# A change to a kernel

A Trainium2 kernel in raw Bass for eight cores. Each change is traced through the code before it is run; then its result is given, and at the end why.

## The inputs

From the reference program:

~~~python
D_MODEL = 1024
BATCH = 16
SEQ = 2048
DEPTH = 1
RET_HEADS = 4
RET_DK = 128
RET_DV = 256
RET_CHUNK = 128
NSA_HEADS = 8
NSA_KV_GROUPS = 2
NSA_GROUP_HEADS = NSA_HEADS // NSA_KV_GROUPS
NSA_DK = 64
CMP_BLOCK = 32
CMP_STRIDE = 16
CMP_HIDDEN = 256
SEL_BLOCK = 64
SEL_TOPK = 8
WINDOW = 512
D_FF = 2816
CONV_W = 3
EPS = 1e-6
NEG = -1e30
FORCE = 1e9
IN_SIZES = (RET_HEADS * RET_DK, RET_HEADS * RET_DK, RET_HEADS * RET_DV, RET_HEADS * RET_DV,
            NSA_HEADS * NSA_DK,
            NSA_KV_GROUPS * NSA_DK, NSA_KV_GROUPS * NSA_DK, NSA_KV_GROUPS * NSA_DK,
            NSA_KV_GROUPS * NSA_DK, NSA_KV_GROUPS * NSA_DK, NSA_KV_GROUPS * NSA_DK,
            3 * NSA_HEADS, D_MODEL, D_MODEL)
N_IN = sum(IN_SIZES)
def setup_inputs(seed: int = 0) -> dict:
    key = jax.random.key(seed)
    ks = jax.random.split(key, 24)
    f32 = jnp.float32
    def nrm(k, shape, fan_in):
        return jax.random.normal(k, shape, f32) * (fan_in ** -0.5)
    def gain(k, shape):
        return 1.0 + 0.01 * jax.random.normal(k, shape, f32)
    L = DEPTH
    return {
        "x": jax.random.normal(ks[0], (BATCH, SEQ, D_MODEL), f32),
        "norm_mix": gain(ks[1], (L, D_MODEL)),
        "w_in": nrm(ks[2], (L, D_MODEL, N_IN), D_MODEL),
        "ret_gn_g": gain(ks[3], (L, RET_HEADS * RET_DV)),
        "cmp_pos_k": 0.02 * jax.random.normal(ks[4], (L, CMP_BLOCK, NSA_DK), f32),
        "cmp_w1_k": nrm(ks[5], (L, CMP_BLOCK * NSA_DK, CMP_HIDDEN), CMP_BLOCK * NSA_DK),
        "cmp_b1_k": 0.01 * jax.random.normal(ks[6], (L, CMP_HIDDEN), f32),
        "cmp_w2_k": nrm(ks[7], (L, CMP_HIDDEN, NSA_DK), CMP_HIDDEN),
        "cmp_pos_v": 0.02 * jax.random.normal(ks[8], (L, CMP_BLOCK, NSA_DK), f32),
        "cmp_w1_v": nrm(ks[9], (L, CMP_BLOCK * NSA_DK, CMP_HIDDEN), CMP_BLOCK * NSA_DK),
        "cmp_b1_v": 0.01 * jax.random.normal(ks[10], (L, CMP_HIDDEN), f32),
        "cmp_w2_v": nrm(ks[11], (L, CMP_HIDDEN, NSA_DK), CMP_HIDDEN),
        "w_ret_o": nrm(ks[12], (L, RET_HEADS * RET_DV, D_MODEL), RET_HEADS * RET_DV),
        "w_nsa_o": nrm(ks[13], (L, NSA_HEADS * NSA_DK, D_MODEL), NSA_HEADS * NSA_DK),
        "w_out": nrm(ks[14], (L, D_MODEL, D_MODEL), D_MODEL),
        "norm_ffn": gain(ks[15], (L, D_MODEL)),
        "w_up": nrm(ks[16], (L, D_MODEL, 2 * D_FF), D_MODEL),
        "conv_w": nrm(ks[17], (L, CONV_W, D_FF), CONV_W),
        "conv_b": 0.01 * jax.random.normal(ks[18], (L, D_FF), f32),
        "w_down": nrm(ks[19], (L, D_FF, D_MODEL), D_FF),
        "norm_final": gain(ks[20], (D_MODEL,)),
    }
~~~

## The kernel

This version passes the check below. Parts that the changes do not touch are left out, as marked.

~~~python
import contextlib
import numpy as np
import ml_dtypes
import concourse.bass as bass
import concourse.mybir as mybir
from concourse.bass_utils import run_bass_kernel_spmd
F32 = mybir.dt.float32
BF16 = mybir.dt.bfloat16
ALU = mybir.AluOpType
AF = mybir.ActivationFunctionType
AXX = mybir.AxisListType.X
S_LEN = 2048
D = 1024
DFF = 2816
NFC = DFF // 128
# ... lines 16 to 19 left out
TT = 256
NSEQ = 2
NTOK = NSEQ * S_LEN
NTL = NTOK // TT
TPS = S_LEN // TT
class Lane:
    def __init__(self, eng, own=None):
# ... lines 27 to 30 left out
    def wait_ge(self, sem, value):
        if value > self.seen.get(sem.name, 0):
            self.seen[sem.name] = value
            self.e.wait_ge(sem, value)
# ... lines 35 to 38 left out
def ordinals(order, *kinds):
    out = {}
    for lab in order:
        if lab[0] in kinds:
            out[lab] = len(out) + 1
    return out
def running(order, kinds, of):
    out = [0]
    for lab in order:
        if lab[0] in kinds:
            out.append(out[-1] + of.get(lab[0], 0))
    return out
def make_consts():
    c = {}
    bf = ml_dtypes.bfloat16
# ... lines 54 to 74 left out
    c["c_qaug"] = qaug.reshape(2 * 4, 4 * S_LEN).astype(bf)
    kaug = np.stack([t // 128, t % 128, np.ones(S_LEN), np.ones(S_LEN)]).astype(np.float64)
    c["c_kaug"] = kaug.astype(bf)
    pc = 16 * np.arange(127) + 31
    caug = np.stack([pc // 128, pc % 128, np.ones(127), np.ones(127)]).astype(np.float64)
    c["c_caug"] = caug.astype(bf)
# ... lines 81 to 87 stand in the diff
    cur = tt // 64
    jj = np.arange(32)
    force = (jj[None, None, :] == 0) | (jj[None, None, :] == cur[:, :, None]) | (jj[None, None, :] == cur[:, :, None] - 1)
    fut = jj[None, None, :] > cur[:, :, None]
    Bm = 1e9 * force - 1e9 * fut
    c["c_impB"] = np.ascontiguousarray(Bm.transpose(1, 0, 2).reshape(128, 16 * 32)).astype(bf)
    cs = 16 * np.arange(127)
    js = 64 * np.arange(32)
    ovl = ((cs[:, None] < js[None, :] + 64) & (cs[:, None] + 32 > js[None, :])).astype(f)
    c["c_ovl"] = np.concatenate([np.full((127, 1), 2.0, f), ovl], axis=1).astype(bf)
    return c
class Prog:
# ... lines 100 to 103 left out
    def din(self, name, shape, dt=F32):
        self.in_names.append(name)
        return self.nc.dram_tensor(name, list(shape), dt, kind="ExternalInput").ap()
    def sb(self, name, shape, dt):
        self.uid += 1
        return self.st.enter_context(self.nc.sbuf_tensor(f"s{self.uid}_{name}", list(shape), dt))
    def sem(self, name):
        return self.sst.enter_context(self.nc.semaphore(name))
    def build(self):
# ... lines 113 to 131 left out
        self.cd = {}
# ... lines 133 to 139 left out
        self.hT_scr = nc.dram_tensor("hT_scr", [128, 8, NTOK], BF16, kind="Internal").ap()
        self.wup_scr = nc.dram_tensor("wup_scr", [NFC, 128, 2048], BF16, kind="Internal").ap()
# ... lines 142 to 146 left out
        self.wgb_scr = nc.dram_tensor("wgb_scr", [128, 8192], BF16, kind="Internal").ap()
        self.wout_scr = nc.dram_tensor("wout_scr", [128, 8192], BF16, kind="Internal").ap()
        self.vs_scr = nc.dram_tensor("vs_scr", [128, NTOK // 128, 130], BF16, kind="Internal").ap()
        self.vw_scr = nc.dram_tensor("vw_scr", [128, NTOK // 128, 130], BF16, kind="Internal").ap()
        with contextlib.ExitStack() as st, contextlib.ExitStack() as sst:
            self.st, self.sst = st, sst
            self.banks = [st.enter_context(nc.psum_tensor(f"psf{i}", [128, 512], F32)) for i in range(7)]
# ... lines 154 to 167 left out
            self.s_wf = [self.sem(f"wf{j}") for j in range(22)]
# ... lines 169 to 192 left out
        self.xn = [self.sb(f"xn{i}", [128, D], BF16) for i in range(n)]
# ... lines 194 to 218 left out
    def pass_a(self):
        nc = self.nc
        ident, psb, banks = self.ident, self.psb, self.banks
        xt, xn, ss, junk, mhalf = self.xt, self.xn, self.ss, self.junk, self.mhalf
        lg = np.log1p(-np.exp2(-5.0 - np.arange(4, dtype=np.float64)))
        decay = [float(np.exp(lg[h] * 128)) for h in range(4)]
        gen = banks[0:3]
# ... lines 226 to 235 left out
        hTs = [self.sb(f"hTA{b}", [128, 8, TT], BF16) for b in range(2)]
# ... lines 237 to 247 left out
        maT = self.sb("maT", [128, 8, TT], BF16)
# ... lines 249 to 251 left out
        on = self.sb("on4", [128, D], F32)
# ... lines 253 to 260 left out
        def project(t):
            out = [("tr", t, 0), ("tr", t, 1)]
            out += [("q", t, 0), ("k", t, 0), ("q", t, 1), ("k", t, 1)]
            out += [("v", t, 0, 0), ("v", t, 0, 1), ("zt", t, 0), ("g", t, 0, 0), ("g", t, 0, 1)]
            out += [("v", t, 1, 0), ("v", t, 1, 1), ("zt", t, 1), ("g", t, 1, 0), ("g", t, 1, 1)]
            return out
        order = [("sq", k // 2, k % 2) for k in range(4)]
        halves = [project(t) for t in range(2)]
        for t in range(2):
            order += [("xn", t, 0), ("xn", t, 1)] + halves[t][0:6]
        for half in halves:
            order += half[6:9] + half[11:14]
        for half in halves:
            order += half[9:11] + half[14:16]
        for t in range(NTL):
            fill = []
# ... lines 277 to 288 stand in the diff
            core = []
            for c in range(2):
                core += [("inner", t, c), ("mix", t, c), ("kv", t, c, 0), ("kv", t, c, 1), ("norm", t, c)]
            n = 0
            for i, lab in enumerate(core):
                order.append(lab)
                upto = ((i + 1) * len(fill) + len(core) - 1) // len(core)
                order += fill[n:upto]
                n = max(n, upto)
        t = NTL - 1
# ... lines 299 to 316 left out
        s_gen, s_ga, s_gd = self.sem("r_gen"), self.sem("r_ga"), self.sem("r_gd")
# ... lines 318 to 323 left out
        s_st, s_h, s_kv = self.sem("r_st"), [self.sem(f"r_h{i}") for i in range(2)], [self.sem(f"r_kv{i}") for i in range(2)]
        def pe_body(eng):
            pe = Lane(eng)
            def gen_bank(lab):
                i = gi[lab]
                if i > 3:
                    pe.wait_ge(s_ga, gen_act[i - 3])
                    pe.wait_ge(s_gd, gen_dve[i - 3])
# ... lines 332 to 338 left out
            for lab in order:
# ... lines 340 to 376 left out
                elif kind in ("ga", "ya"):
                    cc = lab[2]
# ... lines 379 to 473 left out
        def act_body(eng):
            act = Lane(eng, s_act)
            for lab in order:
# ... lines 477 to 510 left out
                elif kind == "ga":
                    cc = lab[2]
# ... lines 513 to 556 left out
        def dve_body(eng):
# ... lines 558 to 565 left out
            for lab in order:
# ... lines 567 to 649 left out
                elif kind == "ya":
                    cc = lab[2]
# ... lines 652 to 708 left out
        def sp_body(eng):
            sp = Lane(eng)
# ... lines 711 to 775 left out
    def b_order(self):
# ... lines 777 to 780 left out
        order, fin, free = [], {}, {"SP": 0.0, "PE": 0.0, "ACT": 0.0, "DVE": 0.0, "POOL": 0.0}
        waiting = []
# ... lines 783 to 799 left out
        def ready_at(item):
            lab, us, follow, group, others = item
# ... lines 802 to 808 left out
        def take(item):
            lab, us, follow, group, others = item
# ... lines 811 to 819 left out
        def run(main, begin, end):
# ... lines 821 to 823 left out
            while any(s for k in kinds for s in k):
# ... lines 825 to 836 left out
                else:
                    nxt = [max([0.0] + [fin[f] for f in w[3]]) for w in waiting if all(f in fin for f in w[3])]
# ... lines 839 to 846 left out
        def pairs_of(n):
            out = []
            for p in self.pairs[n]:
# ... lines 850 to 855 left out
                prev = [("X",) + self.plist[m - 3]] if m >= 3 else []
# ... lines 857 to 889 left out
        def group(name, pieces, us, follow, engine, ev, ev_us, more=()):
            out = []
            for i in range(pieces):
                lab = name + (i,)
                last = i == pieces - 1
                others = [(ev, engine, ev_us, [lab])] + list(more) if last else []
                out.append((lab, us, follow if i == 0 else [], (name, ev), others))
            return out
        def prologue(n):
            q = []
            for rr in range(2):
                ev = self.qev(n, rr)
                q += group(("q", n, rr), 2, 0.87, [], "ACT" if ev[0] == "qea" else "DVE", ev, 1.3)
            out = [q]
            for sub in range(2):
                k = (n, sub)
                old = (n, 0) if sub else (n - 1, 1)
                two = (n - 1, sub)
                s = []
                for g in range(2):
                    ring = [("c_po",) + two + (0,)] if n else []
                    s += group(("c_score",) + k + (g,), 1, 0.22, [self.qev(n, 0), self.qev(n, 1)] + ring, "ACT", ("c_exp",) + k + (g,), 0.6,
                               [(("c_mask",) + k, "DVE", 0.75, [("c_exp",) + k + (0,), ("c_exp",) + k + (1,)])] if g else [])
                s += group(("c_pi",) + k, 1, 0.3, [("c_mask",) + k], "DVE", ("c_imp",) + k, 1.0)
                s += group(("c_po",) + k, 1, 0.3, [("c_mask",) + k], "DVE", ("c_o",) + k, 1.0,
                           [(("c_top",) + k, "DVE", 2.0, [("c_imp",) + k, ("c_o",) + k])])
# ... lines 916 to 936 stand in the diff
        run([], prologue(0), [])
        for n in range(NTL):
            waiting.append((("ldm", n), "SP", 0.0, [("wo", n - 1, 1, 1, 1)] if n >= 1 else []))
            for sub in range(2):
                waiting.append((("ldx", n, sub), "SP", 0.0, [("woev", n - 1, sub, 0), ("woev", n - 1, sub, 1)] if n >= 1 else []))
            if n >= 1 and n + 1 < NTL:
# ... lines 943 to 951 stand in the diff
        return order
    def pass_b(self):
# ... lines 954 to 956 left out
        scb, gen, acc = self.banks[0:3], self.banks[3:6], [self.banks[6], self.bank7]
# ... lines 958 to 961 left out
        KST = [[self.KV0[:, g * S_LEN:(g + 1) * S_LEN] for g in range(2)], [self.sb(f"KST1{g}", [128, S_LEN], BF16) for g in range(2)]]
        KWT = [[self.KV0[:, (2 + g) * S_LEN:(3 + g) * S_LEN] for g in range(2)], [self.sb(f"KWT1{g}", [128, S_LEN], BF16) for g in range(2)]]
        VS1 = [self.sb(f"VS1{s}", [128, 16, 2, 65], BF16) for s in range(NSEQ)]
        VW1 = [self.sb(f"VW1{s}", [128, 16, 2, 65], BF16) for s in range(NSEQ)]
        wgb = self.sb("wgb", [128, 8, D], BF16)
        wout = self.sb("wout", [128, 8, D], BF16)
        w2 = self.w2s
        xt = [self.sb(f"xt{i}", [128, D], F32) for i in range(2)]
        cmask = self.sb("cmask", [128, 2048], BF16)
# ... lines 971 to 973 left out
        hTs = [self.sb(f"hTB_{b}", [128, 8, TT], BF16) for b in range(3)]
        QTs = [[self.sb(f"QT{b}{g}", [128, 4, TT], BF16) for g in range(2)] for b in range(2)]
        maT = self.sb("maTN", [128, 8, TT], BF16)
        nso = self.sb("nso", [128, 2, 512], BF16)
        noT = self.sb("noT", [128, 4, TT], BF16)
        SELB = [self.sb(f"SELB{i}", [128, 96], BF16) for i in range(2)]
# ... lines 980 to 982 left out
        rdc = [self.sb(f"rdc{i}", [128, 16], F32) for i in range(2)]
        rdd = [self.sb(f"rdd{i}", [128, 4], F32) for i in range(4)]
# ... lines 985 to 992 stand in the diff
            out = []
            for sub in range(2):
# ... lines 995 to 1000 left out
            self.pairs.append(out)
        order = self.b_order()
        pi = ordinals(order, "A")
        xi = ordinals(order, "X")
# ... lines 1005 to 1007 left out
        mi = ordinals(order, "B")
        GEN = {"q": 2, "gb": 2, "wo": 2, "no": 1, "otr": 1, "c_score": 1, "c_pi": 1, "c_po": 1, "c_selT": 1}
        gs, ge = {}, {}
        for lab in order:
            if lab[0] in GEN:
                if lab[-1] == 0:
                    gs[lab[:-1]] = len(gs) + 1
                if lab[-1] == GEN[lab[0]] - 1:
                    ge[lab[:-1]] = len(ge) + 1
        g_list = list(gs)
        reader = {"c_score": "c_exp", "c_pi": "c_imp", "c_po": "c_o", "c_selT": "c_sel", "gb": "gbev", "no": "noev", "wo": "woev", "otr": "otrev"}
        ga = ordinals(order, "c_exp", "qea", "gbev")
# ... lines 1020 to 1030 stand in the diff
        s_kz = [self.sem(f"a_kz{i}") for i in range(NSEQ)]
        s_h = [self.sem(f"a_h{i}") for i in range(3)]
        s_x = [self.sem(f"a_x{i}") for i in range(2)]
        s_m, s_wb = self.sem("a_m"), self.sem("a_wb")
        s_ks = [self.sem(f"a_ks{i}") for i in range(NSEQ)]
        s_qa = [self.sem(f"a_qa{i}") for i in range(2)]
        s_gen, s_ga, s_gd = self.sem("a_gen"), self.sem("a_ga"), self.sem("a_gd")
        s_cm, s_ct = self.sem("a_cm"), self.sem("a_ct")
        s_sc, s_exp, s_mask, s_pv = self.sem("a_sc"), self.sem("a_exp"), self.sem("a_mask"), self.sem("a_pv")
        s_fin, s_add, s_nso, s_mer = self.sem("a_fin"), self.sem("a_add"), self.sem("a_nso"), self.sem("a_mer")
        s_o = [self.sem(f"a_o{i}") for i in range(2)]
        def pe_body(eng):
            pe = Lane(eng)
            def gen_bank(g):
                i = gs[g]
                if i > 3:
                    was = g_list[i - 4]
                    ev = self.qev(*was[1:]) if was[0] == "q" else (reader[was[0]],) + was[1:]
                    if ev in ga:
                        pe.wait_ge(s_ga, ga[ev])
                    else:
                        pe.wait_ge(s_gd, gd[ev])
                return gen[(i - 1) % 3]
            def q_ready(n):
                pe.wait_ge(s_qa[n % 2], 64 * (n // 2 + 1))
                for rr in range(2):
                    ev = self.qev(n, rr)
                    if ev in ga:
# ... lines 1059 to 1065 stand in the diff
                g_id = lab[:-1]
                if kind == "q":
                    rr, dr = lab[2], lab[3]
                    bank = gen_bank(g_id)
                    pe.wait_ge(self.s_wn, 32)
                    pe.wait_ge(s_h[n % 3], 32 * (n // 3 + 1))
                    for kc in range(8):
                        ins = eng.matmul(bank[:, dr * TT:(dr + 1) * TT], lhsT=wnq[:, kc, 2 * rr + dr, :, :].rearrange("p g d -> p (g d)"), rhs=hTs[n % 3][:, kc, :],
                                         start=(kc == 0), stop=(kc == 7))
                    if dr == 1:
                        ins.then_inc(s_gen, 1)
                elif kind == "gb":
                    cc, dc = lab[2], lab[3]
                    bank = gen_bank(g_id)
                    pe.wait_ge(s_wb, 16)
                    for kc in range(8):
                        ins = eng.matmul(bank[:, dc * TT:(dc + 1) * TT], lhsT=wgb[:, kc, (cc + dc) * 128:(cc + dc + 1) * 128], rhs=hTs[n % 3][:, kc, :], start=(kc == 0), stop=(kc == 7))
                    if dc == 1:
                        ins.then_inc(s_gen, 1)
                elif kind == "c_score":
                    sub, g = lab[2], lab[3]
# ... lines 1087 to 1090 left out
                    eng.matmul(bank[0:nb, :].rearrange("p (r t) -> p r t", r=4), lhsT=KCM[s][g][0:KD[g], 0:nb],
                               rhs=QTs[b][g][0:KD[g], :, sub * 128:(sub + 1) * 128], start=True, stop=True).then_inc(s_gen, 1)
# ... lines 1093 to 1105 left out
                elif kind == "c_selT":
# ... lines 1107 to 1109 left out
                    eng.matmul(bank[0:96, 0:128], lhsT=SELB[sub][:, :], rhs=ident[:, :], start=True, stop=True).then_inc(s_gen, 1)
                elif kind == "A":
# ... lines 1112 to 1118 left out
                    pe.wait_ge(s_gd, gd[("c_sel", n, sub)])
                    pe.wait_ge(s_exp, p - 3)
                    eng.matmul(scb[(p - 1) % 3][:, :].rearrange("p (r t) -> p r t", r=4), lhsT=KT[0:KD[g], j * 128:(j + 1) * 128],
                               rhs=QTs[b][g][0:KD[g], :, sub * 128:(sub + 1) * 128], start=True, stop=True).then_inc(s_sc, 1)
# ... lines 1123 to 1145 left out
                elif kind == "no":
                    cc = lab[2]
                    bank = gen_bank(g_id)
                    pe.wait_ge(s_gd, gd[("otrev", n, 0)])
                    pe.wait_ge(s_gd, gd[("otrev", n, 1)])
                    for dc in range(2):
                        for k4 in range(4):
                            ins = eng.matmul(bank[:, dc * TT:(dc + 1) * TT], lhsT=wno[:, k4, (cc + dc) * 128:(cc + dc + 1) * 128], rhs=noT[:, k4, :], start=(k4 == 0), stop=(k4 == 3))
                    ins.then_inc(s_gen, 1)
                elif kind == "wo":
                    sub, half, piece = lab[2], lab[3], lab[4]
                    bank = gen_bank(g_id)
                    pe.wait_ge(s_wb, 32)
                    pe.wait_ge(s_mer, mgi[("merge", n, 6)])
                    for cc in range(4 * piece, 4 * piece + 4):
                        ins = eng.matmul(bank[:, :], lhsT=maT[:, cc, sub * 128:(sub + 1) * 128], rhs=wout[:, cc, half * 512:(half + 1) * 512], start=(cc == 0), stop=(cc == 7))
                    if piece == 1:
                        ins.then_inc(s_gen, 1)
        def act_body(eng):
            act = Lane(eng, s_act)
            for lab in order:
                kind, n = lab[0], lab[1]
                if kind == "c_exp":
# ... lines 1169 to 1171 left out
                    act.wait_ge(s_gen, ge[src])
                    if n >= 1:
                        act.wait_ge(s_gen, ge[("c_pi", n - 1, sub)])
                        act.wait_ge(s_gen, ge[("c_po", n - 1, sub)])
                    eng.activation(out=cpe[sub][0:nb, g, :], in_=gen[(gs[src] - 1) % 3][0:nb, :], func=AF.Exp, scale=0.125).then_inc(s_ga, 1)
                elif kind == "qea":
                    rr = lab[2]
                    src = ("q", n, rr)
                    bank = gen[(gs[src] - 1) % 3]
                    act.wait_ge(s_gen, ge[src])
                    if n >= 2:
                        act.wait_ge(s_sc, last_pair[n - 2])
                    for g in range(2):
# ... lines 1185 to 1194 stand in the diff
                    if p > 7:
                        act.wait_ge(s_pv, vi[("C",) + self.plist[p - 8]])
                    eng.activation(out=pe_[(p - 1) % 7][:], in_=scb[(p - 1) % 3][:, :], func=AF.Exp, scale=0.125).then_inc(s_exp, 1)
        def dve_body(eng):
# ... lines 1199 to 1208 stand in the diff
            for lab in order:
                kind, n = lab[0], lab[1]
                b = n % 2
                if kind == "qev":
                    rr = lab[2]
                    src = ("q", n, rr)
                    bank = gen[(gs[src] - 1) % 3]
                    dve.wait_ge(s_gen, ge[src])
                    if n >= 2:
                        dve.wait_ge(s_sc, last_pair[n - 2])
                    for g in range(2):
                        ins = eng.tensor_copy(out=QTs[b][g][QROW[g], 2 * rr:2 * rr + 2, :], in_=bank[QROW[g], :].rearrange("p (a n) -> p a n", a=2))
                    ins.then_inc(s_gd, 1)
                elif kind == "c_mask":
# ... lines 1223 to 1226 left out
                    dve.wait_ge(s_c, 64)
                    for g in range(2):
                        dve.wait_ge(s_ga, ga[("c_exp", n, sub, g)])
                    eng.tensor_tensor(out=pe3, in0=pe3, in1=cmask[0:nb, i * 128:(i + 1) * 128].unsqueeze(1).to_broadcast([nb, 8, 128]), op=ALU.mult).then_inc(s_cm, 1)
                elif kind == "c_imp":
# ... lines 1232 to 1234 left out
                    dve.wait_ge(s_gen, ge[src])
                    if n >= 1:
                        dve.wait_ge(s_gd, gd[("c_o", n - 1, sub)])
# ... lines 1238 to 1240 left out
                    eng.tensor_tensor(out=it8[sub][:], in0=bank3[:, :, 1:33], in1=rdc[sub][:, 0:8].unsqueeze(2).to_broadcast([128, 8, 32]), op=ALU.mult).then_inc(s_gd, 1)
                elif kind == "c_o":
# ... lines 1243 to 1246 left out
                    dve.wait_ge(s_gen, ge[src])
                    if n >= 2:
                        dve.wait_ge(s_nso, nsi[("nso", n - 2, sub)])
                    eng.tensor_tensor(out=ONSs[b][sub][:], in0=bank3, in1=rdc[sub][:, 8:16].unsqueeze(2).to_broadcast([128, 8, 64]), op=ALU.mult).then_inc(s_gd, 1)
                elif kind == "c_top":
# ... lines 1252 to 1254 left out
                    dve.wait_ge(s_gd, gd[("c_imp", n, sub)])
                    if n >= 1:
                        dve.wait_ge(s_gen, ge[("c_selT", n - 1, sub)])
# ... lines 1258 to 1265 left out
                elif kind == "c_sel":
                    sub = lab[2]
                    src = ("c_selT",) + lab[1:]
                    dve.wait_ge(s_gen, ge[src])
                    for g in range(2):
                        ins = eng.tensor_copy(out=QTs[b][g][SROW[g], :, sub * 128:(sub + 1) * 128], in_=gen[(gs[src] - 1) % 3][SROW[g], 0:128].unsqueeze(1).to_broadcast([32, 4, 128]))
                    ins.then_inc(s_gd, 1)
# ... lines 1273 to 1293 left out
                elif kind == "otrev":
                    sub = lab[2]
                    src = ("otr", n, sub)
                    dve.wait_ge(s_gen, ge[src])
                    if n >= 1:
                        dve.wait_ge(s_gen, ge[("no", n - 1, 6)])
# ... lines 1300 to 1310 stand in the diff
                    src = ("wo", n, sub, half)
                    k = 2 * n + sub
                    xs = xt[k % 2][:, half * 512:(half + 1) * 512]
                    dve.wait_ge(s_gen, ge[src])
                    dve.wait_ge(s_x[k % 2], 16 * (k // 2 + 1))
                    eng.tensor_tensor(out=xs, in0=xs, in1=gen[(gs[src] - 1) % 3][:, :], op=ALU.add).then_inc(s_gd, 1)
        def pool_body(eng):
            pool = Lane(eng, s_pool)
            pool.settle(eng.memset(KWT[0][0][64:96, :], 0.0))
            pool.settle(eng.memset(KST[0][1][32:64, :], 0.0))
            eng.memset(KWT[0][1][0:64, :], 0.0).then_inc(s_kz[0], 1)
            for lab in order:
                kind, n = lab[0], lab[1]
                b = n % 2
                if kind == "S":
# ... lines 1326 to 1329 left out
                    pool.wait_ge(s_gd, gd[("c_o", n, sub)])
                    pool.wait_ge(s_add, si[lab] - 1)
                    eng.tensor_tensor(out=dst, in0=dst, in1=ft[(d - 1) % 2][:], op=ALU.add).then_inc(s_add, 1)
                elif kind == "nso":
                    sub = lab[2]
                    pool.wait_ge(s_add, si[("S", n, sub, 1, 1)])
                    if n >= 1:
                        pool.wait_ge(s_gen, ge[("otr", n - 1, sub)])
# ... lines 1338 to 1347 stand in the diff
                src = self.k_scr.rearrange("p k n -> k p n")[d, g * 64:(g + 1) * 64, :]
                eng.dma_start(out=KT[s][g][QROW[g], :], in_=src[:, s * S_LEN:(s + 1) * S_LEN]).then_inc(s_ks[s], 16)
                if KT is KST:
                    eng.dma_start(out=KT[s][g][SROW[g], :], in_=self.cd["c_ehot"]).then_inc(s_ks[s], 16)
            def load_values(s, V, scr):
                eng.dma_start(out=V[s][:].rearrange("p k g d -> p k (g d)"), in_=scr[:, s * 16:(s + 1) * 16, :]).then_inc(s_ks[s], 16)
            def halves(dst, scr, n, sem):
                for sub in range(2):
                    c0 = self.at(n, sub)[2] * 128
                    eng.dma_start(out=dst[:, :, sub * 128:(sub + 1) * 128], in_=scr[:, :, c0:c0 + 128]).then_inc(sem, 16)
            def positions(n):
                for sub in range(2):
                    c0 = self.at(n, sub)[1] * 128
# ... lines 1361 to 1388 stand in the diff
                    r0 = self.at(n, sub)[2] * 128
                    sp.wait_ge(s_o[sub], 16 * n)
                    eng.dma_start(out=xt[sub][:], in_=self.x[r0:r0 + 128, :]).then_inc(s_x[sub], 16)
                elif kind == "ldm":
                    if n >= 1:
                        sp.wait_ge(s_gen, ge[("wo", n - 1, 1, 1)])
                    halves(maT, self.mav, n, s_m)
                elif kind == "ldh" and n >= 2:
                    if n >= 3:
# ... lines 1398 to 1406 stand in the diff
                    r0 = self.at(n, sub)[2] * 128
                    if gd[lab] == max(gd[("woev", n, sub, h)] for h in range(2)):
                        sp.wait_ge(s_gd, gd[lab])
                        eng.dma_start(out=self.x1_scr[r0:r0 + 128, :], in_=xt[sub][:]).then_inc(s_o[sub], 16)
            for k in range(2):
                sp.wait_ge(s_o[k], 16 * NTL)
# ... lines 1413 to 1418 left out
    def pass_f(self):
        nc = self.nc
        ident, psb, banks = self.ident, self.psb, self.banks
        xt, xn, ss, junk = self.xt, self.xn, self.ss, self.junk
        mhalf = self.mhalf
        wupB = self.sb("wupB", [128, 6, 2048], BF16)
        wups = self.wups + [wupB[:, i, :] for i in range(6)]
# ... lines 1426 to 1432 left out
        hTs = [self.sb(f"hTF{b}", [128, 8, TT], BF16) for b in range(2)]
# ... lines 1434 to 1438 left out
        order = [("sq", 0, 0), ("sq", 0, 1), ("xn", 0, 0), ("tr", 0, 0), ("xn", 0, 1), ("tr", 0, 1)]
# ... lines 1440 to 1465 left out
        for lab in order:
# ... lines 1467 to 1472 left out
        for lab in order:
# ... lines 1474 to 1484 left out
        s_c, s_g = self.sem("f_c"), self.sem("f_g")
# ... lines 1486 to 1528 left out
        def act_body(eng):
            act = Lane(eng, s_act)
            for lab in order:
                kind, t = lab[0], lab[1]
                if kind == "sq":
# ... lines 1534 to 1536 left out
                    eng.activation(out=junk[:], in_=xt[k % 4][:], func=AF.Square, scale=1.0 / 32, accum_out=ss[k % 4][:]).then_inc(s_sq, 1)
                elif kind == "tr":
                    sub = lab[2]
                    act.wait_ge(s_tr, ti[lab])
                    if t >= 2:
                        act.wait_ge(s_b, ui[("up", t - 2, NFC - 1)])
                    eng.copy(out=hTs[t % 2][:, :, sub * 128:(sub + 1) * 128], in_=psb[:].rearrange("p (k j) -> p k j", k=8)).then_inc(s_psb, 1)
                elif kind == "conv":
                    fc = lab[2]
                    pa = banks[bank_of[("a", t, fc)] % 7]
                    act.wait_ge(s_c, 48)
# ... lines 1548 to 1556 left out
                    eng.activation(out=t1r[(xi[lab] - 1) % 3][:], in_=pa[:, 2:2 + TT], func=AF.Copy, scale=cw[:, fc * 3 + 2:fc * 3 + 3]).then_inc(s_t1, 1)
# ... lines 1558 to 1564 left out
                elif kind == "fsq":
# ... lines 1566 to 1569 left out
                    eng.activation(out=junk[:], in_=xt[k % 4][:], func=AF.Square, scale=1.0 / 32, accum_out=fss[k % 2][:]).then_inc(s_sq, 1)
# ... lines 1571 to 1579 left out
        def dve_body(eng):
            dve = Lane(eng, s_dve)
            for lab in order:
                kind, t = lab[0], lab[1]
                if kind == "xn":
                    k = 2 * t + lab[2]
                    dve.wait_ge(s_g, 16)
                    dve.wait_ge(s_rs, pi[("sq", t, lab[2])])
                    if k >= 3:
                        dve.wait_ge(s_tr, ti[("tr", (k - 3) // 2, (k - 3) % 2)])
                    eng.scalar_tensor_tensor(out=xn[k % 3][:], in0=xt[k % 4][:], scalar=ss[k % 4][:, 0:1], in1=gff[:], op0=ALU.mult, op1=ALU.mult).then_inc(s_xn, 1)
                elif kind == "conv":
# ... lines 1592 to 1594 left out
                    dve.wait_ge(s_c, 48)
                    dve.wait_ge(s_t1, xi[lab])
                    dve.settle(eng.scalar_tensor_tensor(out=t1[:], in0=pa[:, 1:1 + TT], scalar=cw[:, fc * 3 + 1:fc * 3 + 2], in1=t1[:], op0=ALU.mult, op1=ALU.add))
                    eng.scalar_tensor_tensor(out=t1[:], in0=pa[:, 0:TT], scalar=cw[:, fc * 3:fc * 3 + 1], in1=t1[:], op0=ALU.mult, op1=ALU.add).then_inc(s_rd, 1)
                elif kind == "glu":
# ... lines 1600 to 1604 left out
                    eng.tensor_tensor(out=uT[:, fc, :], in0=ger[(m - 1) % 2][:], in1=banks[bank_of[("b", t, fc)] % 7][:, 0:TT], op=ALU.mult).then_inc(s_rd, 1)
                elif kind == "down":
# ... lines 1607 to 1609 left out
                    eng.tensor_tensor(out=xs, in0=xs, in1=banks[bank_of[lab] % 7][:, :], op=ALU.add).then_inc(s_rd, 1)
                elif kind == "fin":
                    k = 2 * t + lab[2]
                    dve.wait_ge(s_rs, pi[("fsq", t, lab[2])])
                    dve.wait_ge(s_o[k % 2], 16 * (k // 2))
# ... lines 1615 to 1626 stand in the diff
                f1 = min(NFC, 4 * i + 4)
# ... lines 1628 to 1634 stand in the diff
                elif kind == "fin":
                    k = 2 * t + lab[2]
                    sp.wait_ge(s_ob, k + 1)
                    eng.dma_start(out=self.out[k * 128:(k + 1) * 128, :], in_=osb[k % 2][:]).then_inc(s_o[k % 2], 16)
            for i in range(2):
                sp.wait_ge(s_o[i], 16 * NTL)
# ... lines 1641 to 1692 left out
~~~

## The check

Each version is built for the chip and then run in the instruction-level simulator with its race detector on. The run must end, and the outputs must be finite and agree with the reference within bounds. A version can fail by a data race, a semaphore race, a deadlock, NaN or inf, wrong values, a read of memory that it has not written, or a refusal by the build. The simulator fills memory that was never written with NaN and refuses most reads of bytes that still belong to an earlier tile. The race detector takes semaphore waits and drains, with what follows from them, as order. Queue order serves between TensorE's matmuls and transposes, except in the row-tile case below; on another engine it does not order a compute instruction's write after an earlier compute instruction's read, whatever the distance. It also counts as data races, when nothing orders them, two engines on one PSUM bank and 32-partition quadrant, reads included; two matmuls from different row tiles of one tiling mode into one bank and quadrant; and two Pool instructions in which different Q7 cores both read or both write the same 16 partitions, the cores being counted from each operand's start partition. A wait on an engine's compute instruction covers its earlier compute instructions. Most reads of SBUF or PSUM bytes last written under another tensor's name are refused, padding included.

## Change 1, to the kernel above

~~~diff
--- before.py
+++ after.py
@@ -81,7 +81,8 @@
     c["c_ehot"] = (-30000.0 * (np.arange(32)[:, None] == (t[None, :] // 64))).astype(f).astype(bf)
     tt = (128 * np.arange(16)[:, None] + np.arange(128)[None, :])
     cm = (pc[:, None, None] <= tt[None, :, :]).astype(f)
-    c["c_cmask"] = np.ascontiguousarray(cm.reshape(127, 16 * 128)).astype(bf)
+    c["c_cmask"] = np.zeros((128, 16 * 128), bf)
+    c["c_cmask"][0:127] = cm.reshape(127, 16 * 128).astype(bf)
     kb = np.arange(128)
     c["c_caus"] = (kb[:, None] <= kb[None, :]).astype(f).astype(bf)
     c["c_far"] = (kb[:, None] > kb[None, :]).astype(f).astype(bf)
@@ -277,12 +278,12 @@
             if 1 <= t < NTL - 1:
                 fill += [("sq", t + 1, 0), ("sq", t + 1, 1)]
             fill += [("key", t, 0), ("val", t, 0), ("val", t, 1)]
+            new = project(t + 1) if 1 <= t < NTL - 1 else []
+            if new:
+                fill += [("xn", t + 1, 0), ("xn", t + 1, 1)]
             if t >= 1:
                 fill += [("rot", t - 1, 1)]
             fill += [("key", t, 1)]
-            new = project(t + 1) if 1 <= t < NTL - 1 else []
-            if new:
-                fill += [("xn", t + 1, 0), ("xn", t + 1, 1)]
             ya = [("ya", t - 1, cc) for cc in range(4)] if t >= 1 else []
             fill += ya[0:1] + new[0:1] + ya[1:3] + new[1:2] + ya[3:4] + [("ga", t, 0)] + new[2:] + [("ga", t, 1)]
             fill += [("rot", t, 0), ("ga", t, 2), ("ga", t, 3)]
@@ -916,21 +917,23 @@
                 s += group(("c_selT",) + k, 1, 0.06, [("c_top",) + k], "DVE", ("c_sel",) + k, 1.4)
                 out.append(s)
             return out
+        def gates(n):
+            gb = []
+            for cc in range(0, 8, 2):
+                prev = [("merge", n - 1, cc)] if n else []
+                gb += group(("gb", n, cc), 2, 0.87, prev, "ACT", ("gbev", n, cc), 0.6)
+            return gb
         def epilogue(n):
             e = []
             for sub in range(2):
                 e += group(("otr", n, sub), 1, 0.22, [("nso", n, sub)], "DVE", ("otrev", n, sub), 0.69)
-            gb = []
-            for cc in range(0, 8, 2):
-                prev = [("noev", n, cc - 4)] if cc >= 4 else []
-                gb += group(("gb", n, cc), 2, 0.87, prev, "ACT", ("gbev", n, cc), 0.6)
             for cc in range(0, 8, 2):
                 e += group(("no", n, cc), 1, 0.87, [("otrev", n, 0), ("otrev", n, 1), ("gbev", n, cc)], "DVE", ("noev", n, cc), 0.69,
                            [(("merge", n, cc), "POOL", 1.17, [("noev", n, cc)])])
             for sub in range(2):
                 for half in range(2):
                     e += group(("wo", n, sub, half), 2, 0.86, [("merge", n, 6)], "DVE", ("woev", n, sub, half), 0.69)
-            return [gb, e]
+            return [e]
         self.plist, self.dlist, pending = [], [], []
         self.left, self.first, self.last = {}, {}, {}
         order += [("ldh", 0), ("ldq", 0), ("ldh", 1), ("ldq", 1)]
@@ -943,9 +946,12 @@
                 waiting.append((("ldq", n + 1), "SP", 0.0, [("A",) + p for p in self.pairs[n - 1]]))
             if n + 2 < NTL:
                 waiting.append((("ldh", n + 2), "SP", 0.0, [("gb", n - 1, 6, 1), ("q", n - 1, 1, 1)] if n >= 1 else []))
-            begin, end = prologue(n + 1) if n + 1 < NTL else [], epilogue(n - 1) if n else []
+            begin, end = prologue(n + 1) if n + 1 < NTL else [], [gates(n)] + (epilogue(n - 1) if n else [])
             if 4 <= n < 8:
                 waiting.append((("ldw", n), "SP", 0.0, []))
+            if n == NTL - 1:
+                waiting.append((("ldn", n), "SP", 0.0, [("q", n, 1, 1)]))
+                waiting.append((("ldk", n), "SP", 0.0, [("A",) + p for p in self.pairs[n]]))
             run(pairs_of(n), begin, end)
         run([], [], epilogue(NTL - 1))
         settle_others(1e9)
@@ -985,8 +991,7 @@
         imps = [self.sb(f"imp{i}", [128, 2, 40], F32) for i in range(2)]
         it8 = [self.sb(f"it8_{i}", [128, 8, 32], F32) for i in range(2)]
         ft = [self.sb(f"ft{i}", [128, 4, 64], F32) for i in range(2)]
-        sgb = [self.sb(f"sgb{i}", [128, 2 * TT], F32) for i in range(2)]
-        tmb = [self.sb(f"tmb{i}", [128, 2 * TT], F32) for i in range(2)]
+        sgb = [self.sb(f"sgb{i}", [128, 2 * TT], F32) for i in range(4)]
         qaug = self.cd["c_qaug"].rearrange("a (r t) -> a r t", r=4)
         self.pairs = []
         for n in range(NTL):
@@ -1020,11 +1025,8 @@
         gd = ordinals(order, "qev", "c_imp", "c_o", "c_sel", "noev", "woev", "otrev")
         cmi = ordinals(order, "c_mask")
         cti = ordinals(order, "c_top")
-        noi = ordinals(order, "noev")
         mgi = ordinals(order, "merge")
         nsi = ordinals(order, "nso")
-        gbi = ordinals(order, "gbev")
-        at_noi = {v: k for k, v in noi.items()}
         last_pair = {n: max(pi[("A",) + p] for p in self.pairs[n]) for n in range(NTL)}
         s_act, s_dve = self.sem("a_act"), self.sem("a_dve")
         s_c, s_zero, s_pool = self.sem("a_c"), self.sem("a_zero"), self.sem("a_pool")
@@ -1059,7 +1061,6 @@
                         pe.wait_ge(s_ga, ga[ev])
                     else:
                         pe.wait_ge(s_gd, gd[ev])
-            pe.wait_ge(s_zero, 1)
             for lab in order:
                 kind, n = lab[0], lab[1]
                 b = n % 2
@@ -1185,10 +1186,11 @@
                         ins = eng.copy(out=QTs[n % 2][g][QROW[g], 2 * rr:2 * rr + 2, :], in_=bank[QROW[g], :].rearrange("p (a n) -> p a n", a=2))
                     ins.then_inc(s_ga, 1)
                 elif kind == "gbev":
-                    src, m = ("gb",) + lab[1:], gbi[lab]
+                    src = ("gb",) + lab[1:]
                     act.wait_ge(s_gen, ge[src])
-                    act.wait_ge(s_gd, gd[at_noi[m - 2]] if m > 2 else 0)
-                    eng.activation(out=sgb[(m - 1) % 2][:], in_=gen[(gs[src] - 1) % 3][:, :], func=AF.Tanh, scale=0.5).then_inc(s_ga, 1)
+                    if n >= 1:
+                        act.wait_ge(s_mer, mgi[("merge", n - 1, lab[2])])
+                    eng.activation(out=sgb[lab[2] // 2][:], in_=gen[(gs[src] - 1) % 3][:, :], func=AF.Tanh, scale=0.5).then_inc(s_ga, 1)
                 elif kind == "X":
                     p = xi[lab]
                     act.wait_ge(s_sc, p)
@@ -1199,10 +1201,10 @@
             dve = Lane(eng, s_dve)
             for bb in range(2):
                 for g in range(2):
-                    eng.memset(QTs[bb][g][(64, 0)[g]:(96, 64)[g], :, :], 0.0)
+                    ins = eng.memset(QTs[bb][g][(64, 0)[g]:(96, 64)[g], :, :], 0.0)
+                ins.then_inc(s_zero, 1)
             for k in range(2):
-                ins = eng.memset(SELB[k][:], 0.0)
-            ins.then_inc(s_zero, 1)
+                eng.memset(SELB[k][:], 0.0)
             eng.memset(KWT[1][0][64:96, :], 0.0)
             eng.memset(KST[1][1][32:64, :], 0.0)
             eng.memset(KWT[1][1][0:64, :], 0.0).then_inc(s_kz[1], 1)
@@ -1300,11 +1302,10 @@
                     eng.tensor_copy(out=noT[:, :, sub * 128:(sub + 1) * 128], in_=gen[(gs[src] - 1) % 3][:, :].rearrange("p (k j) -> p k j", k=4)).then_inc(s_gd, 1)
                 elif kind == "noev":
                     cc = lab[2]
-                    src, m = ("no", n, cc), noi[lab]
+                    src = ("no", n, cc)
                     dve.wait_ge(s_gen, ge[src])
                     dve.wait_ge(s_ga, ga[("gbev", n, cc)])
-                    dve.wait_ge(s_mer, m - 2)
-                    eng.scalar_tensor_tensor(out=tmb[(m - 1) % 2][:], in0=sgb[(gbi[("gbev", n, cc)] - 1) % 2][:], scalar=1.0, in1=gen[(gs[src] - 1) % 3][:, :],
+                    eng.scalar_tensor_tensor(out=sgb[cc // 2][:], in0=sgb[cc // 2][:], scalar=1.0, in1=gen[(gs[src] - 1) % 3][:, :],
                                              op0=ALU.add, op1=ALU.mult).then_inc(s_gd, 1)
                 elif kind == "woev":
                     sub, half = lab[2], lab[3]
@@ -1338,10 +1339,9 @@
                     eng.tensor_copy(out=nso[:, sub, :], in_=ONSs[b][sub][:].rearrange("p h d -> p (h d)")).then_inc(s_nso, 1)
                 elif kind == "merge":
                     cc = lab[2]
-                    m = noi[("noev", n, cc)]
                     pool.wait_ge(s_gd, gd[("noev", n, cc)])
                     pool.wait_ge(s_m, 32 * (n + 1))
-                    eng.tensor_tensor(out=maT[:, cc:cc + 2, :], in0=tmb[(m - 1) % 2][:].rearrange("p (a n) -> p a n", a=2), in1=maT[:, cc:cc + 2, :], op=ALU.add).then_inc(s_mer, 1)
+                    eng.tensor_tensor(out=maT[:, cc:cc + 2, :], in0=sgb[cc // 2][:].rearrange("p (a n) -> p a n", a=2), in1=maT[:, cc:cc + 2, :], op=ALU.add).then_inc(s_mer, 1)
         def sp_body(eng):
             sp = Lane(eng)
             def load_keys(s, g, KT, d):
@@ -1361,28 +1361,45 @@
                     for g in range(2):
                         eng.dma_start(out=QTs[n % 2][g][AROW[g], :, sub * 128:(sub + 1) * 128], in_=qaug[g * 4:(g + 1) * 4, :, c0:c0 + 128]).then_inc(s_qa[n % 2], 16)
             halves(hTs[0], self.hT_scr, 0, s_h[0])
-            eng.dma_start(out=cmask[0:127, :], in_=self.cd["c_cmask"]).then_inc(s_c, 16)
+            load_keys(1, 0, KWT, 3)
+            load_keys(1, 1, KWT, 3)
+            load_values(1, VW1, self.vw_scr)
             sp.wait_ge(s_zero, 1)
             positions(0)
+            eng.dma_start(out=cmask[:], in_=self.cd["c_cmask"]).then_inc(s_c, 16)
             for dst, src in ((impB, "c_impB"), (caus, "c_caus"), (far, "c_far")):
                 eng.dma_start(out=dst[:], in_=self.cd[src]).then_inc(s_c, 16)
+            halves(hTs[1], self.hT_scr, 1, s_h[1])
+            sp.wait_ge(s_zero, 2)
+            positions(1)
+            load_keys(1, 0, KST, 2)
+            load_keys(1, 1, KST, 2)
+            load_values(1, VS1, self.vs_scr)
             for s in (1, 0):
-                for g in range(2):
-                    load_keys(s, g, KWT, 3)
-                    load_keys(s, g, KST, 2)
-                load_values(s, VW1, self.vw_scr)
-                load_values(s, VS1, self.vs_scr)
+                if s == 0:
+                    for g in range(2):
+                        load_keys(s, g, KWT, 3)
+                        load_keys(s, g, KST, 2)
+                    load_values(s, VW1, self.vw_scr)
+                    load_values(s, VS1, self.vs_scr)
                 sp.wait_ge(s_kz[s], 1)
                 for g in range(2):
                     for KT in (KWT, KST):
                         eng.dma_start(out=KT[s][g][AROW[g], :], in_=self.cd["c_kaug"]).then_inc(s_ks[s], 16)
-            halves(hTs[1], self.hT_scr, 1, s_h[1])
             eng.dma_start(out=wgb[:].rearrange("p k n -> p (k n)"), in_=self.wgb_scr).then_inc(s_wb, 16)
             eng.dma_start(out=wout[:].rearrange("p k n -> p (k n)"), in_=self.wout_scr).then_inc(s_wb, 16)
             for lab in order:
                 kind, n = lab[0], lab[1]
                 if kind == "ldw":
                     for f in (2 * n - 8, 2 * n - 7):
+                        eng.dma_start(out=self.wups[f], in_=self.wup_scr[f]).then_inc(self.s_wf[f], 16)
+                elif kind == "ldn":
+                    sp.wait_ge(s_gen, ge[("q", n, 1)])
+                    for f in (12, 13):
+                        eng.dma_start(out=self.wups[f], in_=self.wup_scr[f]).then_inc(self.s_wf[f], 16)
+                elif kind == "ldk":
+                    sp.wait_ge(s_sc, last_pair[n])
+                    for f in range(8, 12):
                         eng.dma_start(out=self.wups[f], in_=self.wup_scr[f]).then_inc(self.s_wf[f], 16)
                 elif kind == "ldx":
                     sub = lab[2]
@@ -1398,9 +1415,8 @@
                         sp.wait_ge(s_gen, ge[("gb", n - 3, 6)])
                         sp.wait_ge(s_gen, ge[("q", n - 3, 1)])
                     halves(hTs[n % 3], self.hT_scr, n, s_h[n % 3])
-                elif kind == "ldq" and n >= 1:
-                    if n >= 2:
-                        sp.wait_ge(s_sc, last_pair[n - 2])
+                elif kind == "ldq" and n >= 2:
+                    sp.wait_ge(s_sc, last_pair[n - 2])
                     positions(n)
                 elif kind == "woev":
                     sub = lab[2]
@@ -1615,12 +1631,12 @@
                     eng.scalar_tensor_tensor(out=osb[k % 2][:], in0=xt[k % 4][:], scalar=fss[k % 2][:, 0:1], in1=gfin[:], op0=ALU.mult, op1=ALU.mult).then_inc(s_ob, 1)
         def sp_body(eng):
             sp = Lane(eng)
-            for k in range(2):
+            for k in range(4):
                 eng.dma_start(out=xt[k][:], in_=self.x1_scr[k * 128:(k + 1) * 128, :]).then_inc(s_x[k], 16)
             eng.dma_start(out=gff[:], in_=self.g_ffn_row).then_inc(s_g, 16)
             for dst, src in ((cw, self.convw), (cb, self.convb), (gfin, self.g_fin)):
                 eng.dma_start(out=dst[:], in_=src).then_inc(s_c, 16)
-            for fc in range(8, NFC):
+            for fc in range(14, NFC):
                 eng.dma_start(out=wups[fc], in_=self.wup_scr[fc]).then_inc(self.s_wf[fc], 16)
             wd = self.wdn_scr.rearrange("(f p) n -> p f n", p=128)
             for i in range(6):
@@ -1628,7 +1644,7 @@
                 eng.dma_start(out=wdn[:, 4 * i:f1, :], in_=wd[:, 4 * i:f1, :]).then_inc(s_wd[i], 16)
             for lab in order:
                 kind, t = lab[0], lab[1]
-                if kind == "sq" and t >= 1:
+                if kind == "sq" and t >= 2:
                     k = 2 * t + lab[2]
                     sp.wait_ge(s_ob, k - 3)
                     eng.dma_start(out=xt[k % 4][:], in_=self.x1_scr[k * 128:(k + 1) * 128, :]).then_inc(s_x[k % 4], 16)
~~~

### Trace

1. The diff, in order.
- `c_cmask` grows from 127 to 128 rows, with a zero last row.
- Pass A moves `("xn", t+1, *)` ahead of `("rot", t-1, 1)` and `("key", t, 1)`.
- `gates(n)` takes the `gb` groups out of `epilogue(n)`; they now run in tile n's own run.
- New `ldn`, `ldk` labels at n = 15.
- Four `sgb` tiles replace two `sgb` and two `tmb`; `noi`, `gbi`, `at_noi` go.
- PE drops its `s_zero` wait.
- `gbev` waits on `s_mer`; `noev` writes `sgb` in place; `merge` reads `sgb`.
- The DVE start increments `s_zero` once per `bb`, and no longer after `SELB`.
- The SP start is reordered, with `positions(1)` put in front.
- Pass F preloads four `xt` and loads `wups` from 14.

2. Mask. The array is [128, 2048] and the load is `cmask[:]`, also [128, 2048]. The reader takes `cmask[0:nb, ...]`. Loads on `s_c` remain one plus three, so 64 matches `dve.wait_ge(s_c, 64)`. The declaration of `self.cd` is left out; nothing printed fixes 127 for it.

3. Pass A order. Could `xn(t+1)` now precede something it needs? `sq(t+1, 0)` and `sq(t+1, 1)` are appended just before `key(t,0)`, still ahead. The transposes that free an `xn` slot belong to tiles already projected. `new` is defined before its uses; at t = 0 and t = 15 it is empty, as before. The bodies of `rot`, `key` and `xn` there are left out. Indices such as `gi` come from the order list.

4. Gate order. Run 0 has end = `[gates(0)]`, with no follow. Run 1 has `gates(1)`, `epilogue(0)`: `gb(1,0)` follows `merge(0,0)`, which follows `noev(0,0)`, `no(0,0)`, `gbev(0,0)`; the last is from run 0. Run 15 has `gates(15)` and `epilogue(14)`; the final run has `epilogue(15)`. Does a cycle appear? The new gate edge goes from `merge(n-1,cc)` to `gb(n,cc)`, and no label of epilogue(n-1) needs `gb(n)`. The two are separate streams, so a blocked gate does not stop `e`. Each new wait points to an earlier label of the common order, provided the partly hidden `run` puts a follow before its follower. No cycle is found.

5. `sgb` reuse. Slot `cc // 2` is 0..3 for cc 0, 2, 4, 6. For n = 1, cc = 2: ACT waits `s_mer >= mgi[("merge",0,2)]` before overwriting slot 1. That merge waited on `noev(0,2)`, so the DVE read and write and the Pool read are all finished. `noev(1,2)` waits on `ga[("gbev",1,2)]`, and `merge(1,2)` on its `gd`. The dropped `s_mer, m - 2` wait protected `tmb`, which is gone; the gbev wait carries the replacement. In place with equal shapes [128, 512] F32 and one PSUM input is legal on VectorE. Pool reads only SBUF. Space is equal: four tiles before and after.

6. `hTs` and `wgb`. `gb(n)` reads `hTs[n%3]`, on which `q(n)` already waited on PE. `ldh(n)` still waits for `gb(n-3,6)` and `q(n-3,1)`. `gb(0)` waits `s_wb >= 16`; SP issues that load after `s_zero` and `s_kz`, which come from DVE and Pool prologues that wait on nothing from PE. No deadlock there.

7. Removed PE wait on `s_zero`. What orders the zeroed `QTs` rows before PE reads them? `positions(0)` is issued after `s_zero >= 1`, `positions(1)` after 2; each posts 4 x 16 = 64 on `s_qa[b]`, and `q_ready` waits 64 * (n//2 + 1). The first increment follows both g of bb 0, the second both of bb 1, on one engine. The order passes through SP. The call of `q_ready` for `c_score` is on a hidden line; its positional rows needed that wait already.

8. `SELB`. The old increment after it is gone, and `c_top` writes into it. Is that write ordered after the memset? `dve.wait_ge(s_gd, gd[("c_imp", n, sub)])` waits for a DVE instruction later than the memset, and a wait on an engine's compute instruction covers its earlier compute instructions. PE's `c_selT` read comes after `c_top` by its hidden wait, and a wait on `c_top` covers the memset too.

9. SP loads. `load_keys(1, *, KWT, 3)` now precedes every wait. It writes only `QROW[g]`; the memsets touch 64:96 for g 0 and 0:64 or 32:64 for g 1. `gen[...][SROW[g], 0:128]` with `bank[0:96]` fits SROW 64:96 and 0:32, and `load_keys` writes `c_ehot` only into KST, where the one memset is 32:64 for g 1, so `c_ehot` rows also miss the memsets. `AROW` loads stay behind `s_kz[s]`. Per sequence `s_ks` still gets 2 + 4 + 2 + 4 = 12 loads. `positions(1)` is issued once, since `ldq` now acts only for n >= 2.

10. Early weight loads. `wups` is 16 tiles plus six of `wupB`. Which buffers tiles 8..13 overlay is left out. `ldn` waits for `ge[("q",15,1)]`, the final use of `wnq`; two tiles equal its 8 x 512 columns. `ldk` waits for `last_pair[15]`, the last `A`, after every read of `KV0`; its 8192 columns are four tiles. If those are the overlays, the waits close the reuse. `s_wf[8..13]` get one 16 each, and pass F starts at 14, so none is doubled. When `wup_scr` is filled is not printed; tiles 0..7 are read from it at n = 4.

11. Pass F. `xt[0..3]` are loaded once each on `s_x[k]`; k = 2, 3 formerly waited for `s_ob >= -1` and 0, hence nothing. At k = 4 the wait is `s_ob >= 1`, the `fin` of k = 0, which frees slot 0. `x1_scr` rows were stored before the closing `s_o` waits.

12. Forecast. No fault was found. The riskiest new access is the DMA into `wups[8..13]` while pass B still runs; `sp.wait_ge(s_sc, last_pair[n])` and the `q` wait close it under the overlay that the sizes suggest. The residue is hidden aliasing and hidden scheduler lines. A pass is expected.

Verdict before the run: it passes the check (chance of passing: 82 in 100).

### Result

The version failed with a semaphore race.

~~~text
SemaphoreRace: PE (I-10867) waits for semaphore $187 a_wb >= 16, which can be met by SP (I-25620) (incremented it to 16) and also by SP (I-25621) (incremented it to 32): on hardware the wait may pass after either.
~~~

## Trying a fix

PE's I-10867 waits for `a_wb >= 16`, the wait in the `gb` branch. SP's I-25620 and I-25621 raise that semaphore to 16 and 32; they fit the adjacent `wgb` and `wout` loads, 16 each. For the wait for 16 nothing orders these two DMAs' increments: being on one queue does not, and engine completions of both can together make 16. `wout`'s increment is ordered neither after the wait nor after `wgb`'s, so 16 does not identify `wgb`. Step 6 saw only deadlock here. The change set it off by putting `gates(n)` in tile n's own run, making `gb(0)` wait earlier. A repair must make the gate wait unambiguous. Waiting for 32, the entire total, does so without another semaphore or an SP stall, and keeps the early gates. The `wo` wait already uses 32.

~~~diff
--- before.py
+++ after.py
@@ -1079,5 +1079,5 @@
                     cc, dc = lab[2], lab[3]
                     bank = gen_bank(g_id)
-                    pe.wait_ge(s_wb, 16)
+                    pe.wait_ge(s_wb, 32)
                     for kc in range(8):
                         ins = eng.matmul(bank[:, dc * TT:(dc + 1) * TT], lhsT=wgb[:, kc, (cc + dc) * 128:(cc + dc + 1) * 128], rhs=hTs[n % 3][:, kc, :], start=(kc == 0), stop=(kc == 7))
~~~

With 32 awaited, both loads must have landed and no increment of `s_wb` remains uncounted. Neither load waits on PE: the preceding SP waits use `s_zero` and `s_kz`, raised by the opening DVE and Pool memsets. `Lane` merely omits the later equal wait for `wo`. No buffer or semaphore is added. The remaining risk is a second fault formerly hidden, chiefly in the early `wups` loads, whose aliases are not printed. A pass is likely. Chance of passing: 84 in 100.

The patched version passed the check.

The run confirms that awaiting both loads clears the reported race and shows no second fault; the patched version was not run on a chip. The patch cures the fault but orders more than `gb` needs: the first gate matmuls now also wait for `wout`, which they do not read, so their overlap with that load is given up. The early gates stay. That moving the gates set the report off and that the old wait met the full count are conjectures no run tested.

## Why change 1 failed

Among DMA increments that can still be in flight at the wait, a count names a load only when every other one is ordered after the wait or after the increments that it counts. What kept the wait for 16 unreported before the change is not shown: apart from PE's two waits, no printed line waits on `s_wb`.

A chip can be harmed: the Trainium skill's DMA page states that two DMAs in flight on one semaphore can satisfy a wait through mixed engine completions while data is stale.

The trace in hindsight. Step 6 took "`gb(0)` waits `s_wb >= 16`; SP issues that load after `s_zero` and `s_kz`" and tested only for deadlock, without asking what else increments the semaphore. Step 4 had already found that `gates(0)` now runs in run 0, which should have led to asking whether the wait for 16 had rested on the later position of `gb`.

Step 9 counted increments on `s_ks` but not on `s_wb`. Its "2 + 4 + 2 + 4 = 12 loads" does agree with the printed calls: two KWT keys, four for KST with `c_ehot`, two values, four `c_kaug`. Step 10's "tiles 0..7 are read from it at n = 4" is wrong in detail: `for f in (2 * n - 8, 2 * n - 7)` loads two tiles at each n from 4 to 7. Step 12's "No fault was found" repeats the omission. Its riskiest access, the DMA into `wups[8..13]`, is not what failed, and the patched version passed with it unchanged.

To carry over. When a change moves a consumer earlier, recount every semaphore it waits on: a threshold below the sum of the DMA increments that can still be in flight together at the wait does not identify which load landed.
